# A change to a kernel

A Trainium2 kernel in raw Bass. Each change is traced through the code before it is run; then its result is given, and at the end why.

## The inputs

From the reference program:

~~~python
D_MODEL = 1024
BATCH = 1
SEQ = 256
DEPTH = 2
CTX_LEN = 256
GRID_W = 64
MLA_HEADS = 8
MLA_NOPE = 64
MLA_ROPE = 32
MLA_V = 64
MLA_QK = MLA_NOPE + MLA_ROPE
Q_LORA = 768
KV_LORA = 256
NA_HEADS = 8
NA_DIM = 64
NA_KH = 8
NA_KW = 16
D_FF = 4 * D_MODEL
N_BRANCH = 2
ROPE_BASE = 10000.0
ROPE_PAIRS = MLA_ROPE // 4
EPS = 1e-6
Q_BLOCK = 128
OFF_CQ = N_BRANCH * D_MODEL
OFF_CKV = OFF_CQ + Q_LORA
OFF_KR = OFF_CKV + KV_LORA
OFF_NA = OFF_KR + MLA_ROPE
IN_COLS = OFF_NA + 3 * NA_HEADS * NA_DIM
N_MEM = 256
GROUP_WIDTH = 512
D_MIX = 4 * GROUP_WIDTH
NORM_EPS = 1e-6
RET_HEADS = 4
RET_HEAD_DIM = 128
RET_CHUNK = 128
SSD_HEADS = 8
SSD_HEAD_DIM = 64
SSD_GROUPS = 2
SSD_STATE = 128
SSD_CONV = 4
SSD_CHUNK = 128
SSD_BC = SSD_GROUPS * SSD_STATE
SSD_CONV_DIM = GROUP_WIDTH + 2 * SSD_BC
SSD_NORM_GROUP = GROUP_WIDTH // SSD_GROUPS
DT_MIN = 1e-3
DT_MAX = 1e-1
A_INIT_MIN = 1.0
A_INIT_MAX = 16.0
SB_HEADS = 4
SB_HEAD_DIM = 128
SB_BLOCK = 128
MEM_HEADS = 4
MEM_HEAD_DIM = 128
def setup_inputs(seed=0):
    out = dict(first_inputs(seed))
    for name, value in second_inputs(seed + 1).items():
        if name != "x":
            out[name + "_2"] = value
    return out
def setup_inputs(seed=0):
    import zlib
    import numpy as np
    out = dict(_drawn_inputs(seed))
    spreads = {}
    factors = {'g_qa': 8.0,
     'g_mla_q': 8.0,
     'g_mla_k': 8.0,
     'g_na_q': 8.0,
     'g_na_k': 8.0,
     'rpb': 8.0,
     'pre_norm_g_2': 2.781,
     'post_norm_g_2': 4.782,
     'conv_b_2': 4.294,
     'd_skip_2': 200.0,
     'ssd_norm_g_2': 18.338,
     'mem_norm_g_2': 8.0}
    for name, (base, spread) in spreads.items():
        noise = np.random.default_rng([zlib.crc32(name.encode()), seed]).standard_normal(out[name].shape)
        drawn = base * np.exp(spread * noise) if base else spread * noise
        out[name] = jnp.asarray(drawn.astype(out[name].dtype))
    for name, factor in factors.items():
        out[name] = (out[name] * factor).astype(out[name].dtype)
    return out
~~~

## The kernel

This version passes the check below. Parts that the changes do not touch are left out, as marked.

~~~python
from contextlib import ExitStack
import numpy as np
import concourse.bass as bass
from concourse import mybir
F32 = mybir.dt.float32
ALU = mybir.AluOpType
ACT = mybir.ActivationFunctionType
AXX = mybir.AxisListType.X
P = 128
D, L, T, TC = 1024, 2, 256, 256
KT = D // P
TT = T + TC
QL, KVL, NH, NOPE, ROPE, VD = 768, 256, 8, 64, 32, 64
QK = NOPE + ROPE
ND = 64
# ... lines 16 to 20 left out
GRID, KW, KH = 64, 16, 8
# ... lines 22 to 44 left out
RAW = 3
# ... lines 46 to 54 left out
def weight_entries():
# ... lines 56 to 111 left out
    def projection(l, name, i=0):
        c0 = starts[name]
# ... lines 114 to 119 left out
    for l in range(L):
# ... lines 121 to 124 left out
        for n, i in enumerate(GATES):
            c0 = (O_RG, O_Z, O_SG, O_MG)[i // 4] + P * (i % 4)
# ... lines 127 to 148 left out
    return 1 if key[0] in SPLIT else 2 if key[0] in PLAIN2 else 3 if key[0] in SPLIT2 else None
# ... lines 150 to 162 left out
def ring_slots(chunks):
    out, small, held, big, pairs = [], {}, [], {}, {}
    for i, (entries, _) in enumerate(chunks):
        kd = kind(entries[0][0])
        new = not i or (kind(chunks[i - 1][0][0][0]) == 1) != (kd == 1)
        if new and kd == 1:
            big = {a: [small[b][1] for b in (2 * a, 2 * a + 1)] for a in range(RAW)}
            pairs = {0: held, 1: None}
            slot, pair = -1, 1
# ... lines 172 to 175 left out
        if kd == 1:
            slot, pair = (slot + 1) % RAW, 1 - pair
# ... lines 178 to 191 left out
def columns(sizes):
    at, out = 0, {}
    for name, n in sizes:
        out[name] = (at, at + n)
        at += n
    return out, at
PARAMS, NPARAMS = columns([
    ("c", 16), ("b_ada", 96), ("g_attn", 16), ("g_mlp", 16), ("g_qa", 12), ("g_kva", 4),
    ("g_mla_q", 2), ("g_mla_qr", 2), ("g_mla_k", 2), ("g_na_q", 2), ("g_na_k", 2),
    ("pre", 16), ("post", 16), ("mem", 16), ("dt_bias", 16), ("a_log", 16)])
CONST, NCONST = columns([("ident", P), ("ones", P), ("pair", P), ("rot", P), ("half", 2), ("eps", 1), ("one", 1),
                         ("cos", T), ("sin", T)])
CONST2, NCONST2 = columns([("gt", P), ("le", 2 * P), ("ge", P), ("causal", W2), ("strict", W2),
                           ("neg", W2), ("decay", 4 * W2), ("cos", T), ("sin", T), ("conv_w", 64), ("conv_b", 16), ("ssd", 8), ("d_skip", 8)])
def program(nc, dram, numbers):
    chunks, place = weight_chunks()
    ctx = ExitStack()
    with ctx:
        def sb(name, shape):
            return ctx.enter_context(nc.sbuf_tensor(name, shape, F32))
# ... lines 212 to 217 left out
        def signal(name, *key, by=1):
            s = sem(name)
            count[name] += by
            assert (name, *key) not in seen, (name, *key)
            seen[(name, *key)] = count[name]
            return s, by
        def event(name, *key):
            assert not numbers or (name, *key) in numbers, (name, *key)
            return sem(name), numbers.get((name, *key), 1)
        def buffers(ring_name, items):
            rings[ring_name], freed[ring_name] = items, [None] * len(items)
        def take(eng, ring_name, key, until, among=None):
            places = among or range(len(rings[ring_name]))
            s = places[turn.get((ring_name, among), 0) % len(places)]
            turn[ring_name, among] = turn.get((ring_name, among), 0) + 1
            if freed[ring_name][s] is not None:
                eng.wait_ge(*event(*freed[ring_name][s]))
            freed[ring_name][s] = until
            seen[("slot", ring_name, key)] = s
            return rings[ring_name][s]
        def chunk_used(i, *a):
# ... lines 239 to 244 stand in the diff
        ring_at = -(-nc.sbuf_base // 32) * 32
        ring = sb("ring", [P, RING, SLOT])
        h_at = ring_at + 4 * RING * SLOT
        h = sb("h", [P, KT, TT])
        wide_at = h_at + 4 * KT * TT
        wide = sb("wide", [P, 16384 + 2 * HALF])
# ... lines 251 to 257 stand in the diff
        cq_last = sb("cq_last", [P, TT])
        assert cq_last_at == rs_at + 4 * 3 * TT
# ... lines 260 to 266 stand in the diff
        gq = sb("gq", [P, 6])
        lowrank_at = -(-nc.sbuf_base // LINE) * LINE
        to_line = (lowrank_at - -(-nc.sbuf_base // 32) * 32) // 4
        if to_line:
            ctx.enter_context(nc.sbuf_tensor("to_line", [P, to_line], F32))
        lowrank = sb("lowrank", [P, 4096])
        assert nc.sbuf_base == lowrank_at + 4 * 4096
        yT_at = -(-nc.sbuf_base // 32) * 32
        yT_all = sb("yT", [P, KT * TT + 2 * HALF])
        yT = yT_all[:, 0:KT * TT].rearrange("p (k t) -> p k t", k=KT)
        prob_at = -(-nc.sbuf_base // 32) * 32
        prob_all = sb("prob", [P, AHEAD + 1, TT])
        probT = sb("probT", [P, 2, 4, T])
        stat = sb("stat", [P, 4, 4])
        c_rows = sb("c_rows", [P, 2, D])
        mod_sum = sb("mod_sum", [P, L, 2, 48])
        def part(name, shape, at):
            return nc.alloc_sbuf_tensor_at(name, shape, F32R, offset=at)
        w_parts = [part("w_parts0", [P, 2, SLOT], ring_at + 4 * RAW * SLOT), part("w_parts1", [P, 2, SLOT], h_at)]
        cq_tmp = part("cq_hi0", [P, 4, TT], tmp_at)
# ... lines 287 to 292 stand in the diff
        h_lo1 = part("h_lo1", [P, KT, TT], h_at)
        b_parts = part("b_parts", [P, 2, KT, TT], wide_at + 4 * 8192)
        b_high = [b_parts[:, 0, :, :], part("b_high1", [P, KT, TT], wide_at + 4 * 8192 - 4 * HALF)[:, :, :]]
        yg_hi = [part("yg_hi0", [P, KT, TT], wide_at), part("yg_hi1", [P, KT, TT], wide_at - 4 * HALF)]
        yg_lo = part("yg_lo", [P, KT, TT], lowrank_at)
        small = ring[:, 0:RAW, :].rearrange("p r (a s) -> p (r a) s", s=SMALL)
        small_lo = part("small_lo", [P, SMALL_RAW, SMALL], ring_at)
        small_hi = part("small_hi", [P, SMALL_HI, SMALL], ring_at + 4 * RAW * SLOT)
        h2_hi = part("h2_hi", [P, KT, T], wide_at + 4 * HALF)
        h2_lo = part("h2_lo", [P, KT, TT], h_at)[:, :, 0:T]
        y2_hi = part("y2_hi", [P, 16, T], yT_at + 4 * HALF)
# ... lines 304 to 322 left out
        buffers("sq", [sq_all[:, i, :] for i in range(4)])
# ... lines 324 to 326 left out
        krope = prob_all
        def p(name, l=None):
            a, b = PARAMS[name]
            n = (b - a) // L if l is not None else b - a
            return par[:, a + (l or 0) * n:a + (l or 0) * n + n]
        def mod(l, s):
            return mod_ctx[:, l, :] if s else p("b_ada", l)
        def c(name):
            return con[:, CONST[name][0]:CONST[name][1]]
        ident, ones, pair, eps, one = c("ident"), c("ones"), c("pair"), c("eps"), c("one")
        cq = lowrank[:, 0:3072].rearrange("p (k t) -> p k t", k=6)
        ckv = lowrank[:, 3072:4096].rearrange("p (k t) -> p k t", k=2)
        bias = lowrank[:, :].rearrange("p (q h k) -> p q h k", q=2, h=NH)
        yg = lowrank[:, :].rearrange("p (k t) -> p k t", k=KT)
        mq = wide[:, 0:4096].rearrange("p (h t) -> p h t", h=NH)
        mk = wide[:, 4096:8192].rearrange("p (h t) -> p h t", h=NH)
        nq = wide[:, 8192:10240].rearrange("p (h t) -> p h t", h=4)
        nk = wide[:, 10240:12288].rearrange("p (h t) -> p h t", h=4)
        product = probT[:, :, :, :].rearrange("p a k t -> p a (k t)")
# ... lines 346 to 433 left out
        def _(pe):
            used = {"chunk": -1, "open": set()}
            def next_bank(*key, until, among=None):
                return take(pe, "bank", key, until, among)
            def weights(*key):
# ... lines 439 to 443 left out
                slot = (small if slots[i][0] > 1 else ring)[:, slots[i][1], :]
# ... lines 445 to 469 left out
            def full(ins, *key, more=False):
                ins.then_inc(*signal("psum_full", *key))
                for piece in used["open"]:
                    seen[("chunk_used", *piece)] = ("psum_full", *key)
                if not more:
                    used["open"] = set()
            def half_full(ins, *key):
                i = place[key][0]
                ins.then_inc(*signal("half_used", *key))
# ... lines 479 to 487 left out
            def sum_squares(name, l, n, w, stationary=ones, among=None):
# ... lines 489 to 491 left out
                for k in range(max(0, n - 2), n):
                    if k == n - 1 or n <= 2:
                        pe.wait_ge(*event("squared", name, l, k))
# ... lines 495 to 497 left out
            def half_sum(name, l, a):
                ps = next_bank("ss", name, l, a, until=("rs_log", name, l, a))
                pe.wait_ge(*event("square_used", name, l, KT - 3, a))
                pe.matmul(ps[:, 0:T], ones, given("sq", (name, l, KT - 2))[:, cut[a]], start=True, stop=False)
                pe.wait_ge(*event("squared", name, l, KT - 1, a))
                mm = pe.matmul(ps[:, 0:T], ones, given("sq", (name, l, KT - 1))[:, cut[a]], start=False, stop=True)
                mm.then_inc(*signal("psum_full", "ss", name, l, a))
            def half_tile(done, n, a, hi, lo, *key):
                ps = next_bank(*key, n, a, until=(done, *key[1:], n, a))
                full(split_linear(ps[:, 0:T], (*key, n), hi[:, :, cut[a]], lo[:, :, cut[a]], None), *key, n, a,
                     more=(a, n) != (1, KT - 1))
            def closing_tiles(done, norm, nl, hi, lo, *key):
                half_tile(done, KT - 2, 0, hi, lo, *key)
                half_tile(done, KT - 1, 0, hi, lo, *key)
                half_tile(done, KT - 2, 1, hi, lo, *key)
# ... lines 513 to 518 stand in the diff
                s = given("sq", ((name, i), l, 0))
                pe.wait_ge(*event("squared", (name, i), l, 0))
                mm = pe.matmul(ps[0:QK, 0:w], ones[0:QK, 0:QK], s[0:QK, 0:w], start=True, stop=True)
                full(mm, "ss", (name, i), l)
            def rotate(key, rows, src, until, among=None):
                ps = next_bank(*key, until=until, among=among)
                mm = pe.matmul(ps[rows, 0:T], c("rot")[rows, rows], src, start=True, stop=True)
# ... lines 526 to 615 left out
            def first_norm():
# ... lines 617 to 624 left out
                for k in range(4):
                    pe.wait_ge(*event("squared", "n1", 0, k))
                    mm = pe.matmul(ps[:, 0:TT], ones, given("sq", ("n1", 0, k))[:, 0:TT], start=k == 0, stop=False)
                    mm.then_inc(*signal("square_summed", "n1", 0, k))
                turn_modulation(0, 5)
                pe.wait_ge(*event("square_used", "n1", 0, 5))
                pe.matmul(ps[:, 0:TT], ones, given("sq", ("n1", 0, 6))[:, 0:TT], start=False, stop=False)
                pe.wait_ge(*event("squared", "n1", 0, 7))
                full(pe.matmul(ps[:, 0:TT], ones, given("sq", ("n1", 0, 7))[:, 0:TT], start=False, stop=True), "ss", "n1", 0)
                modulation(0, 0)
                modulation(0, 1)
                turn_modulation(0, 0)
                turn_modulation(0, 1)
            pe.wait_ge(*event("con_in"))
            for l in range(L):
                t0 = q0(l)
                cw = TT - t0
                if l == 0:
                    pe.wait_ge(*event("silu_c"))
                    first_norm()
                banks = [next_bank("cq", l, i, until=(copied_by("cq", l), "cq", l, i)) for i in range(GROUP)]
                group_w = [split_weights(("cq", l, i)) for i in range(GROUP)]
                for k in range(KT):
# ... lines 648 to 1061 left out
        def _(sp):
            sp.dma_start(par[:, :], dram["par"]).then_inc(*signal("par_in", by=16))
            sp.dma_start(con[:, :], dram["con"]).then_inc(*signal("con_in", by=16))
            def first_chunk(j, after=None):
                if after is not None:
                    sp.wait_ge(*event(f"{'ada' if after in COLUMN_CHUNKS else 'rows'}_in{after}", after))
                name = f"ada_in{j}" if j in COLUMN_CHUNKS else f"rows_in{j}"
                sp.dma_start(ada[:, j, :, :], dram["ada"][j]).then_inc(*signal(name, j, by=16))
            def first_x(a, after):
                sp.wait_ge(*event(f"{'ada' if after in COLUMN_CHUNKS else 'rows'}_in{after}", after))
                half = slice(KT // 2 * a, KT // 2 * a + KT // 2)
                sp.dma_start(x[:, half, :], dram["x"][:, half, :]).then_inc(*signal(f"x_in{a}", by=16))
            at = [0]
            def weight_chunk(i):
                size = chunks[i][1]
                kd, slot, old, _, _ = slots[i]
# ... lines 1078 to 1083 left out
                sp.dma_start(to[:, slot, 0:size], dram["w"][at[0]:at[0] + P * size].rearrange("(p s) -> p s", p=P)).then_inc(*signal(loaded(i), i, by=16))
# ... lines 1085 to 1106 left out
        def _(pool):
            for l in range(L):
# ... lines 1109 to 1117 left out
                for j in range(ADA if l == 0 else 0):
# ... lines 1119 to 1122 left out
                    pool.dma_start(rows1[:, j % 2, :], dram["rows"][j]).then_inc(*signal(f"rows1_in{j % 2}", j, by=16))
# ... lines 1124 to 1130 left out
        def _(act):
            def rms(name, l, n, rows, w, used):
                r = take(act, "rs", (name, l), used)[0:rows, 0:w]
                act.wait_ge(*event("psum_full", "ss", name, l))
                act.activation(r, bank(("ss", name, l))[0:rows, 0:w], ACT.Ln, bias=eps[0:rows, :], scale=1.0 / n).then_inc(*signal("rs_log", name, l))
                act.wait_ge(*event("rs_log", name, l))
                act.activation(r, r, ACT.Exp, scale=-0.5).then_inc(*signal("rs", name, l))
            def square(name, l, k, n, src, rows=slice(0, P), kr=False):
# ... lines 1139 to 1145 left out
                act.activation(s[rows, 0:src.shape[-1]], src, ACT.Square).then_inc(*signal("squared", name, l, k))
            def half_square(name, l, k, a, done):
                s = take(act, "sq", (name, l, k), ("psum_full", "ss", name, l, 1)) if a == 0 else given("sq", (name, l, k))
                act.wait_ge(*event(*done, k, a))
                act.activation(s[:, cut[a]], x[:, k, cut[a]], ACT.Square).then_inc(*signal("squared", name, l, k, a))
            def half_rms(name, l, a, used):
                r = (take(act, "rs", (name, l), used) if a == 0 else given("rs", (name, l)))[:, cut[a]]
                act.wait_ge(*event("psum_full", "ss", name, l, a))
                act.activation(r, bank(("ss", name, l, a))[:, 0:T], ACT.Ln, bias=eps, scale=1.0 / D).then_inc(*signal("rs_log", name, l, a))
                act.wait_ge(*event("rs_log", name, l, a))
# ... lines 1156 to 1168 left out
            def copy_values(name, l, i, t, dst, src_key):
                act.wait_ge(*event("psum_full", *src_key))
                act.activation(dst, bank(src_key)[:, 0:dst.shape[-1]], ACT.Copy).then_inc(*signal("v_copied", name, l, i, t))
            def modulation(l, j):
                row = take(act, "tmp", ("ada", l, j), ("psum_full", "adaT", l, j))
                act.wait_ge(*event("psum_full", "ada", l, j))
                act.activation(row[0:2, 0:256], bank(("ada", l, j))[0:2, 0:256], ACT.Copy).then_inc(*signal("ada_copied", l, j))
            def first_square(k):
                until = ("square_summed", "n1", 0, k) if k < 4 else ("square_used", "n1", 0, max(k, 5) - 1) if k < 6 else ("psum_full", "ss", "n1", 0)
                s = take(act, "sq", ("n1", 0, k), until)
                act.activation(s, x[:, k, :], ACT.Square).then_inc(*signal("squared", "n1", 0, k))
            def softmax(tiles, per, between=None, spare=None):
                for i in range(len(tiles) + AHEAD):
                    if i >= AHEAD:
# ... lines 1183 to 1191 left out
                        act.activation(probT_pair[(i - AHEAD) // 4 % 2 if per == 4 else 0][:, hd % 2, 0:w // P, P * qt:P * qt + P],
                                           bank((g, "T", v))[:, 0:w].rearrange("p (k q) -> p k q", q=P), ACT.Copy).then_inc(*signal("probT", g, v))
# ... lines 1194 to 1208 left out
            def split_half(i, a):
                _, slot, _, pair, before = slots[i]
# ... lines 1211 to 1218 left out
                act.activation(w_parts[pair][:, 0, cols], ring[:, slot, cols], ACT.Copy).then_inc(*signal("w_hi", i, a))
            def split_weights(key, ahead=2, later=0):
                pieces, end = splits_until(split_next["at"], key, ahead, later)
                for i, a in pieces:
# ... lines 1223 to 1225 left out
                    _, slot, _, pair, before = slots[i]
# ... lines 1227 to 1231 left out
                    act.activation(small_hi[:, pair, 0:size], small[:, slot, 0:size], ACT.Copy).then_inc(*signal("w_hi", i))
# ... lines 1233 to 1237 left out
            for l in range(L):
# ... lines 1239 to 1247 left out
                def norm2():
                    rms("n2", l, D, P, cw, ("scaled", "n2", l, KT - 1))
                    for k in range(KT):
# ... lines 1251 to 1254 left out
                        for s in ((1, 0) if t0 == 0 else (0,)):
                            cols = slice((1 - s) * TC, (1 - s) * TC + TC)
                            ins = act.activation(h_hi2[l][:, k, cols], r[:, cols], ACT.Identity,
                                                 bias=mod(l, s)[:, 24 + k:25 + k])
                        ins.then_inc(*signal("h_hi", "n2", l, k))
                if l == 0:
                    for n in range(4):
                        act.wait_ge(*event("psum_full", "c_row", n))
                        act.activation(c_flat[:, 512 * n:512 * n + 512], bank(("c_row", n))[:, :], ACT.Copy).then_inc(*signal("c_row", n))
# ... lines 1264 to 1281 left out
                def high_h(j):
# ... lines 1283 to 1289 left out
                    for s in both:
                        cols = slice((1 - s) * TC, (1 - s) * TC + TC)
                        ins = act.activation(h_hi1[:, k, cols], h[:, k, cols], ACT.Identity, bias=mod(l, s)[:, k:k + 1])
                    ins.then_inc(*signal("h_hi", "n1", l, j))
# ... lines 1294 to 1302 left out
                def projected(name, i, n, c0):
                    split_weights((name, l, i), 3)
                    key = ((name, i), l, 0, 1) if n == 1 else (name, l, i, n)
                    if l and name in ("cq", "nq"):
                        act.wait_ge(*event("psum_full", name, l, i))
                        square(*key, bank((name, l, i))[:, 0:TT - c0])
                        act.activation(heads1[name][:, i, c0:TT], bank((name, l, i))[:, 0:TT - c0],
                                       ACT.Copy).then_inc(*signal("copied1", name, l, i))
# ... lines 1311 to 1316 stand in the diff
                    act.wait_ge(*event("normed", "cq", l, k))
                    act.activation(cq_hi[k][:, t0:TT], cq[:, k, t0:TT], ACT.Copy).then_inc(*signal("cq_hi", l, k))
                def projected_heads(name, c0, behind=None):
                    for i in range(5):
                        if name == "nk":
                            high_cq(i)
                        if i < 4:
                            projected(name, i, 1, c0)
# ... lines 1325 to 1374 left out
                for i in range(6):
# ... lines 1376 to 1382 left out
                    for a in range(2 if part_of == 0 else 0):
                        v = take(act, "sq", ("rope", 2 * g + a, l), ("q_added", l, 2 * g + a))
                        act.activation(v[:, 0:cw], ps, ACT.Square, scale=c("half")[:, a:a + 1]).then_inc(*signal("rope_squared", l, 2 * g + a))
# ... lines 1386 to 1411 left out
                for k in range(KT):
                    act.wait_ge(*event("y_copied", ("na", l), NH // 2 - 1))
                    act.activation(b_high[l][:, k, t0:TT], y_heads(k)[:, t0:TT], ACT.Copy).then_inc(*signal("b_hi", "y", l, k))
                def split_yg(n):
                    act.wait_ge(*event("yg", l, n))
                    act.activation(yg_hi[l][:, n, t0:TT], yg[:, n, t0:TT], ACT.Copy).then_inc(*signal("b_hi", "yg", l, n))
# ... lines 1418 to 1446 left out
                for g in range(NG):
                    for n in range(GT * g, GT * g + GT):
# ... lines 1449 to 1452 left out
                        act.activation(b_high[l][:, n % GT, t0:TT], r, ACT.Copy).then_inc(*signal("b_hi", "ff", l, g, n % GT))
# ... lines 1454 to 1462 left out
            def norm3(l):
# ... lines 1464 to 1473 left out
                for k in range(KT):
                    act.wait_ge(*event("h2", l, k))
                    act.activation(h2_hi[:, k, :], h2[:, k, :], ACT.Copy).then_inc(*signal("h2_hi", l, k))
            def memory_keys(l, i):
                act.wait_ge(*event("psum_full", "memk", l, i))
                act.activation(heads2["memk"][:, i, :], bank(("memk", l, i))[:, 0:T], ACT.Copy).then_inc(*signal("copied2", "memk", l, i))
# ... lines 1480 to 1485 left out
            for lw in range(L):
# ... lines 1487 to 1493 left out
                for name, *i in PROJ2:
# ... lines 1495 to 1507 left out
                    elif name == "dt":
                        act.wait_ge(*event("psum_full", "dt_row", l))
                        act.activation(dt_row[0:8, :], bank(("dt_row", l))[0:8, 0:T], ACT.Copy).then_inc(*signal("dt_row", l))
                        act.activation(delta[:, 5, 0:8], p("a_log", lw), ACT.Exp).then_inc(*signal("a_exp", l))
                    elif name in ("sq", "sk", "mq"):
                        act.wait_ge(*event("psum_full", name, l, i))
                        act.activation(heads2[name][:, i, :], bank((name, l, i))[:, 0:T], ACT.Copy,
                                           scale=float(P) ** -0.5 if name == "mq" else 1.0).then_inc(*signal("copied2", name, l, i))
                        if (name, i) == ("mq", 0):
# ... lines 1517 to 1519 left out
                            act.activation(delta[:, 3, :], delta[:, 2, :], ACT.Ln, bias=one).then_inc(*signal("dt_log", l))
# ... lines 1521 to 1525 left out
                def high_y(k):
                    act.wait_ge(*(event("mem_gated", ("memory", l), k - 12) if k > 11 else event("gated", l, k)))
                    act.activation(y2_hi[:, k, :], y2(k), ACT.Copy).then_inc(*signal("y2_hi", l, k))
# ... lines 1529 to 1560 left out
                def sb_softplus(hd):
# ... lines 1562 to 1566 left out
                    act.activation(s[:, 0:W2], s2[:, 0:W2], ACT.Ln, bias=one).then_inc(*signal("sb_log", l, hd))
# ... lines 1568 to 1576 left out
                def turn_x(j):
                    c, t = divmod(j, 2)
                    if lw + 1 == L:
                        act.wait_ge(*event("psum_full", "x_turn", j))
                        act.activation(x_turned[:, t, 512 * c:512 * c + 512], bank(("x_turn", j))[:, :],
                                       ACT.Copy).then_inc(*signal("x_turned", j))
# ... lines 1583 to 1662 left out
        def _(dve):
            steps = [0]
            def then(ins):
                steps[0] += 1
                ins.then_inc(*signal("vector_step", steps[0]))
                dve.wait_ge(*event("vector_step", steps[0]))
            def copy(name, l, i, dst, rows=slice(0, P)):
                dve.wait_ge(*event("psum_full", name, l, i))
                dve.tensor_copy(dst, bank((name, l, i))[rows, 0:dst.shape[-1]]).then_inc(*signal("copied", name, l, i))
            def add_square(name, l, k, w):
                s, before = (given("sq", (name, l, j))[:, 0:w] for j in (k, k - 1))
                dve.wait_ge(*event("squared", name, l, k))
                if k > 1:
                    dve.wait_ge(*event("square_used", name, l, k - 2))
                else:
                    dve.wait_ge(*event("squared", name, l, 0))
                dve.tensor_tensor(s, s, before, ALU.add).then_inc(*signal("square_used", name, l, k - 1))
            def scale_norm(name, l, k, dst, gain, rows, w, slot, last=True):
                dve.wait_ge(*event("rs", *slot))
                dve.scalar_tensor_tensor(dst, dst, gain, given("rs", slot)[rows, 0:w], ALU.mult, ALU.mult).then_inc(*signal("normed", name, l, k))
# ... lines 1683 to 1715 left out
            def split_half(i, a):
                _, slot, _, pair, _ = slots[i]
# ... lines 1718 to 1720 left out
                dve.tensor_tensor(w_parts[pair][:, 1, cols], ring[:, slot, cols],
                                  w_parts[pair][:, 0, cols].bitcast(F32), ALU.subtract).then_inc(*signal("w_lo", i, a))
            def split_weights(key, ahead=2, later=0):
                pieces, end = splits_until(split_next["at"], key, ahead, later)
                for i, a in pieces:
# ... lines 1726 to 1728 left out
                    _, slot, _, pair, _ = slots[i]
                    size = chunks[i][1]
                    dve.wait_ge(*event("w_hi", i))
                    dve.tensor_tensor(small_lo[:, slot, 0:size], small[:, slot, 0:size],
                                      small_hi[:, pair, 0:size].bitcast(F32), ALU.subtract).then_inc(*signal("w_lo", i))
                split_next["at"] = max(split_next["at"], end)
            def low_ff(k, src, cols, l, g):
                dve.wait_ge(*event("b_hi", "ff", l, g, k))
                dve.tensor_tensor(b_parts[:, 1, k, cols], src, b_high[l][:, k, cols].bitcast(F32),
                                  ALU.subtract).then_inc(*signal("b_lo", "ff", l, g, k))
            dve.wait_ge(*event("par_in"))
            dve.wait_ge(*event("c_exp"))
            then(dve.tensor_scalar(silc[:, 1, :], silc[:, 0, :], 1.0, None, ALU.add))
# ... lines 1742 to 1747 stand in the diff
                                        None, ALU.mult)
                if m % 4 == 3:
                    ins.then_inc(*signal("c_diag", m // 4))
            for i, (name, n) in enumerate((("g_mla_q", QK), ("g_na_q", ND), ("g_mla_qr", QK))):
                then(dve.tensor_scalar(gq[:, 2 * i:2 * i + 2], p(name), float(n) ** -0.5, None, ALU.mult))
# ... lines 1753 to 1760 left out
            def row_products(l, b, w):
# ... lines 1762 to 1764 left out
                for s in range(2):
                    ins = dve.scalar_tensor_tensor((product1 if l else product if b < 40 else product2)[:, s, :], w, 1.0, c_rows[:, s, :], ALU.mult, ALU.mult,
                                                   accum_out=mod_sum[:, l, s, b:b + 1])
                ins.then_inc(*signal("row_used", l, b))
            def row_modulation(b, n):
                cols = slice(b, b + n)
                dve.wait_ge(*event("row_used", 0, b + n - 1))
                for s in (1, 0):
                    ins = dve.tensor_tensor(mod(0, s)[:, cols], mod_sum[:, 0, s, cols], p("b_ada", 0)[:, cols], ALU.add)
                ins.then_inc(*signal("row_mod", b))
# ... lines 1775 to 1796 left out
            def modulation(l, j):
                a = bank(("adaT", l, j))[:, 0:4].rearrange("p (n s) -> p n s", s=2)
                dve.wait_ge(*event("psum_full", "adaT", l, j))
                for s in (1, 0):
                    ins = dve.tensor_tensor(mod(l, s)[:, 2 * j:2 * j + 2], a[:, :, s], p("b_ada", l)[:, 2 * j:2 * j + 2],
                                            ALU.add)
                ins.then_inc(*signal("mod", l, j))
# ... lines 1804 to 1806 left out
            for l in range(L):
                t0 = q0(l)
                cw = TT - t0
                def scale_h(j):
# ... lines 1811 to 1816 left out
                    for s in both:
                        cols = slice((1 - s) * TC, (1 - s) * TC + TC)
                        ins = dve.scalar_tensor_tensor(h[:, k, cols], x[:, k, cols], amp[:, 0, k, s:s + 1],
                                                       given("rs", ("n1", l))[:, cols], ALU.mult, ALU.mult)
                    ins.then_inc(*signal("scaled", "n1", l, j))
                def low_h(j):
                    k, _, both = streams(l)[j]
                    dve.wait_ge(*event("h_hi", "n1", l, j))
                    if l and j < KT:
                        if j == 0:
                            dve.wait_ge(*event("psum_full", "ff2", l - 1, NG - 1, KT - 1, 1))
                        dve.scalar_tensor_tensor(h_lo1[:, k, cut[0]], given("raw", ("n1", l, k))[:, cut[0]], mod(l, 0)[:, k:k + 1],
                                                 h_hi1[:, k, cut[0]].bitcast(F32), ALU.add,
                                                 ALU.subtract).then_inc(*signal("h_lo", "n1", l, j))
                        return
                    for s in both:
                        cols = slice((1 - s) * TC, (1 - s) * TC + TC)
                        ins = dve.scalar_tensor_tensor(h_lo1[:, k, cols], h[:, k, cols], mod(l, s)[:, k:k + 1],
                                                       h_hi1[:, k, cols].bitcast(F32), ALU.add, ALU.subtract)
                    ins.then_inc(*signal("h_lo", "n1", l, j))
                if l == 0:
# ... lines 1838 to 1842 left out
                    for k in (5, 6):
                        s, before = (given("sq", ("n1", 0, i)) for i in (k, k - 1))
                        dve.wait_ge(*event("squared", "n1", 0, k))
                        dve.wait_ge(*(event("squared", "n1", 0, 4) if k == 5 else event("square_used", "n1", 0, 4)))
# ... lines 1847 to 1856 left out
                def half_add(norm, nl, a):
                    s, before = (given("sq", (norm, nl, j))[:, cut[a]] for j in (KT - 2, KT - 3))
                    dve.wait_ge(*event("squared", norm, nl, KT - 2, a))
# ... lines 1860 to 1920 left out
                def projected(name, i, c0):
                    split_weights((name, l, i), 3)
                    if not (l and name in ("cq", "nq")):
                        copy(name, l, i, heads1[name][:, i, c0:TT])
                def scale_head(name, i, c0):
                    gain = gq[:, 2 + l:3 + l] if name == "nq" else p("g_na_k", l)
# ... lines 1927 to 1932 stand in the diff
                                      ALU.subtract).then_inc(*signal("cq_lo", l, k))
                def projected_heads(name, c0, behind=None):
                    for i in range(5):
                        if i < 4:
                            projected(name, i, c0)
                        if name == "nk":
# ... lines 1939 to 1944 stand in the diff
                            row_blocks(1)
                def projected_keys(behind=None):
                    projected("ckv", 0, 0)
                    if behind:
                        behind()
                    projected("ckv", 1, 0)
# ... lines 1951 to 2015 left out
                def add_rope(i):
                    v = given("sq", (("mq", i), l, 0))[:, 0:cw]
                    dve.wait_ge(*event("rope_squared", l, i))
                    dve.wait_ge(*event("squared", ("mq", i), l, 0))
                    dve.tensor_tensor(v, v, given("sq", ("rope", i, l))[:, 0:cw], ALU.add).then_inc(*signal("q_added", l, i))
# ... lines 2021 to 2064 left out
                def y_out(g, pair):
                    qcol, y0 = place_y[g[0]]
                    dve.wait_ge(*event("psum_full", g, "Y", pair))
                    dve.tensor_copy(y_heads(y0 + pair)[:, qcol:qcol + T], bank((g, "Y", pair))[:, 0:T]).then_inc(*signal("y_copied", g, pair))
# ... lines 2069 to 2085 left out
                for k in range(KT):
                    dve.wait_ge(*event("b_hi", "y", l, k))
                    ins = dve.tensor_tensor(b_parts[:, 1, k, t0:TT], y_heads(k)[:, t0:TT],
                                            b_high[l][:, k, t0:TT].bitcast(F32), ALU.subtract)
                    ins.then_inc(*(signal("b_lo", "y", l, k) if k < 4 else signal("b_lo", "y4", l, k - 4)))
                def low_yg(n):
                    dve.wait_ge(*event("b_hi", "yg", l, n))
                    dve.tensor_tensor(yg_lo[:, n, t0:TT], yg[:, n, t0:TT], yg_hi[l][:, n, t0:TT].bitcast(F32),
                                      ALU.subtract).then_inc(*signal("b_lo", "yg", l, n))
# ... lines 2095 to 2119 left out
                def residual(n, base, done, *key):
                    dve.wait_ge(*event("psum_full", *key))
                    for s in ((1, 0) if t0 == 0 else (0,)):
                        cols = slice((1 - s) * TC, (1 - s) * TC + TC)
                        ins = dve.scalar_tensor_tensor(
                            x[:, n, cols], bank(key)[:, cols.start - t0:cols.stop - t0],
                            mod(l, s)[:, base + n:base + n + 1], x[:, n, cols], ALU.mult, ALU.add)
                    ins.then_inc(*signal(done, *key[1:]))
# ... lines 2128 to 2144 left out
                def low_n2(k, a):
                    dve.wait_ge(*event("h_hi", "n2", l, k, a))
                    dve.scalar_tensor_tensor(h_parts[:, 1, k, cut[a]], given("raw", ("n2", l, k, a))[:, cut[a]],
                                             mod(l, a)[:, 24 + k:25 + k], h_hi2[l][:, k, cut[a]].bitcast(F32), ALU.add,
                                             ALU.subtract).then_inc(*signal("h_lo", "n2", l, k, a))
# ... lines 2150 to 2161 left out
                for k in range(KT + 1 if l else 0):
                    if k < KT:
                        r = take(dve, "raw", ("n2", l, k), ("h_lo", "n2", l, k))
                        for s in ((1, 0) if t0 == 0 else (0,)):
                            cols = slice((1 - s) * TC, (1 - s) * TC + TC)
                            ins = dve.scalar_tensor_tensor(
                                r[:, cols], x[:, k, cols], amp[:, 1, k, s:s + 1],
                                given("rs", ("n2", l))[:, cols.start - t0:cols.stop - t0], ALU.mult, ALU.mult)
                        ins.then_inc(*signal("scaled", "n2", l, k))
                    if k:
# ... lines 2172 to 2174 left out
                        for s in ((1, 0) if t0 == 0 else (0,)):
                            cols = slice((1 - s) * TC, (1 - s) * TC + TC)
                            ins = dve.scalar_tensor_tensor(h_parts[:, 1, v, cols], r[:, cols], mod(l, s)[:, 24 + v:25 + v],
                                                           h_hi2[l][:, v, cols].bitcast(F32), ALU.add, ALU.subtract)
                        ins.then_inc(*signal("h_lo", "n2", l, v))
# ... lines 2180 to 2216 left out
            def norm3(l):
                split_weights(("xbc", l - L, 1), 1)
                dve.wait_ge(*event("rs", "n3", l))
                for k in range(KT + 1):
# ... lines 2221 to 2223 left out
                    if k:
                        v = k - 1
                        dve.wait_ge(*event("h2_hi", l, v))
                        dve.tensor_tensor(h2_lo[:, v, :], h2[:, v, :], h2_hi[:, v, :].bitcast(F32),
                                          ALU.subtract).then_inc(*signal("h2_lo", l, v))
# ... lines 2229 to 2232 left out
            for lw in range(L):
# ... lines 2234 to 2242 left out
                for name, *i in PROJ2:
# ... lines 2244 to 2246 left out
                    if name == "xbc":
# ... lines 2248 to 2253 left out
                        for j in range(1, 4):
                            ins = dve.scalar_tensor_tensor(xbc[:, i, j:T], conv_in[:, i, 0:T - j], taps[:, 3 - j:4 - j],
                                                           xbc[:, i, j:T], ALU.mult, ALU.add)
                            then(ins) if j < 3 else ins.then_inc(*signal("conv", l, i))
# ... lines 2258 to 2309 left out
                def low_y(k):
                    dve.wait_ge(*event("y2_hi", l, k))
                    dve.tensor_tensor(y2_rest(k), y2(k), y2_hi[:, k, :].bitcast(F32), ALU.subtract).then_inc(*signal("y2_lo", l, k))
# ... lines 2313 to 2380 left out
                def ret_gated(hd):
                    dve.wait_ge(*event("rs", ("ret", hd), l))
                    dve.wait_ge(*event("squared", ("ret", hd), l, 0))
# ... lines 2384 to 2422 left out
                    dve.tensor_tensor(y2(12 + hd), bank((("memory", l), "Y", hd))[:, 0:T], gate[:, 12 + hd, :],
                                          ALU.mult).then_inc(*signal("mem_gated", ("memory", l), hd))
# ... lines 2425 to 2475 left out
def lay_out(a):
# ... lines 2477 to 2516 left out
    rows = T // GRID
# ... lines 2518 to 2527 left out
    rows = np.ascontiguousarray(np.stack([
# ... lines 2529 to 2535 left out
    return {"w": w, "post": post, "par": par, "rows": rows, "rows0": rows0, "ada": ada, "bias": bias, "mem": feature_major(a["mem_2"][0]),
            "x": feature_major(np.concatenate([a["ctx"][0], a["x"][0]])), **fixed}
def constants():
    i = np.arange(P)
    con = np.zeros((P, NCONST), np.float32)
    put = lambda arr, table, name, v, r=slice(0, P): arr.__setitem__((r, slice(*table[name])), v)
    put(con, CONST, "ident", np.eye(P))
    put(con, CONST, "ones", 1.0)
    put(con, CONST, "pair", (i[:, None] // 64 == i[None, :] // 64))
    rot = np.zeros((ROPE, ROPE))
    for b in (0, 16):
        for m in range(8):
            rot[b + m + 8, b + m] = -1.0
            rot[b + m, b + m + 8] = 1.0
    put(con, CONST, "rot", np.kron(np.eye(P // ROPE), rot))
    put(con, CONST, "half", (i[:, None] % 64 // ROPE == np.arange(2)[None, :]))
    put(con, CONST, "eps", EPS)
    put(con, CONST, "one", 1.0)
# ... lines 2554 to 2558 left out
    put(con, CONST, "cos", np.tile(np.cos(ang), (P // ROPE, 1)))
    put(con, CONST, "sin", np.tile(np.sin(ang), (P // ROPE, 1)))
# ... lines 2561 to 2576 left out
def kernel(**inputs):
# ... lines 2578 to 2585 left out
    _, numbers = build({})
# ... lines 2587 to 2591 left out
~~~

## The check

Each version is built for the chip and then run in the instruction-level simulator with its race detector on. The run must end, and the outputs must be finite and agree with the reference within bounds. A version can fail by a data race, a semaphore race, a deadlock, NaN or inf, wrong values, a read of memory that it has not written, or a refusal by the build. The simulator fills memory that was never written with NaN and refuses most reads of bytes that still belong to an earlier tile.

## Change 1, to the kernel above

~~~diff
--- before.py
+++ after.py
@@ -239,6 +239,10 @@
             return numbers.get(("chunk_used", i, *a), ("none",))
         def given(ring_name, key):
             return rings[ring_name][numbers.get(("slot", ring_name, key), 0)]
+        def square_part(key):
+            return sq_r[:, numbers.get(("slot", "sq", key), 0), :]
+        def two_sums(name, i, l):
+            return name in ("nq", "nk") and (i < 3 or (name == "nq" and l == 1))
         def bank(key):
             return given("bank", key)
         buffers("bank", [ctx.enter_context(nc.psum_tensor(f"bank{i}", [P, 512], F32)) for i in range(BANKS)])
@@ -251,7 +255,9 @@
         assert nc.sbuf_base == wide_at + 4 * (16384 + 2 * HALF)
         x_at = -(-nc.sbuf_base // 32) * 32
         x = sb("x", [P, KT, TT])
+        sq_at = -(-nc.sbuf_base // 32) * 32
         sq_all = sb("sq", [P, 4, TT])
+        assert nc.sbuf_base == sq_at + 4 * 4 * TT
         rs_at = -(-nc.sbuf_base // 32) * 32
         rs_all = sb("rs", [P, 3, TT])
         cq_last_at = -(-nc.sbuf_base // 32) * 32
@@ -260,7 +266,9 @@
         tmp_at = -(-nc.sbuf_base // 32) * 32
         tmp_all = sb("tmp", [P, 4, TT])
         par = sb("par", [P, NPARAMS])
+        con_at = -(-nc.sbuf_base // 32) * 32
         con = sb("con", [P, NCONST])
+        assert nc.sbuf_base == con_at + 4 * NCONST
         mod_ctx = sb("mod_ctx", [P, L, 48])
         amp = sb("amp", [P, 2, KT, 2])
         silc = sb("silc", [P, 3, 16])
@@ -287,6 +295,8 @@
         cq_hi = [cq_tmp[:, i, :] for i in range(4)] + [part("cq_hi4", [P, TT], prob_at + 4 * AHEAD * TT)[:, :],
                                                        part("cq_hi5", [P, TT], cq_last_at)[:, :]]
         cq_lo = part("cq_lo", [P, 6, TT], lowrank_at)
+        sq_r = part("sq_r", [P, 4, TT], sq_at)
+        pair_r = part("pair_r", [P, P], con_at + 4 * CONST["pair"][0])
         h_parts = part("h_parts", [P, 2, KT, TT], wide_at)
         h_hi2 = [h_parts[:, 0, :, :], part("h_hi2", [P, KT, TT], wide_at - 4 * HALF)[:, :, :]]
         h_hi1 = part("h_hi1", [P, KT, TT], yT_at)
@@ -513,6 +523,14 @@
                 half_sum(norm, nl, 0)
                 half_tile(done, KT - 1, 1, hi, lo, *key)
             def head_sum(name, i, l, w, among=None):
+                if two_sums(name, i, l):
+                    ps = next_bank("ss", (name, i), l, until=("rs_log", (name, i), l), among=among)
+                    pe.wait_ge(*event("pair_r"))
+                    pe.wait_ge(*event("square_hi", (name, i), l))
+                    pe.matmul(ps[:, 0:w], pair_r[:, :], square_part(((name, i), l, 1))[:, 0:w], start=True, stop=False)
+                    pe.wait_ge(*event("square_lo", (name, i), l))
+                    mm = pe.matmul(ps[:, 0:w], pair_r[:, :], square_part(((name, i), l, 0))[:, 0:w], start=False, stop=True)
+                    return full(mm, "ss", (name, i), l)
                 if name in ("nq", "nk"):
                     return sum_squares((name, i), l, 1, w, pair)
                 ps = next_bank("ss", (name, i), l, until=("rs_log", (name, i), l), among=among)
@@ -1311,6 +1329,11 @@
                     else:
                         act.wait_ge(*event("copied", name, l, i))
                         square(*key, heads1[name][:, i, c0:TT])
+                    if two_sums(name, i, l):
+                        take(act, "sq", ((name, i), l, 1), ("psum_full", "ss", (name, i), l))
+                        act.wait_ge(*event("squared", (name, i), l, 0))
+                        act.activation(square_part(((name, i), l, 1))[:, 0:TT - c0], given("sq", ((name, i), l, 0))[:, 0:TT - c0],
+                                       ACT.Copy).then_inc(*signal("square_hi", (name, i), l))
                 def head_rms(name, i, c0):
                     rms((name, i), l, ND, P, TT - c0, ("normed", (name, i), l, 0))
                 def high_cq(k):
@@ -1742,6 +1765,7 @@
             then(dve.reciprocal(silc[:, 0, :], silc[:, 1, :]))
             dve.tensor_tensor(silc[:, 2, :], silc[:, 0, :], p("c"), ALU.mult).then_inc(*signal("silu_c"))
             dve.wait_ge(*event("con_in"))
+            dve.tensor_copy(pair_r[:, :], pair).then_inc(*signal("pair_r"))
             dve.wait_ge(*event("silu_c"))
             for m in range(16):
                 ins = dve.tensor_scalar(c_diag[:, P * m:P * m + P], ident, silc[:, 2, 2 * (m % KT) + m // KT:2 * (m % KT) + m // KT + 1],
@@ -1927,6 +1951,11 @@
                     dve.wait_ge(*event("squared", (name, i), l, 0))
                     dve.wait_ge(*event(copied_by(name, l), name, l, i))
                     scale_norm((name, i), l, 0, heads1[name][:, i, c0:TT], gain, slice(0, P), TT - c0, ((name, i), l))
+                def low_square(name, i, w):
+                    dve.wait_ge(*event("square_hi", (name, i), l))
+                    dve.tensor_tensor(square_part(((name, i), l, 0))[:, 0:w], given("sq", ((name, i), l, 0))[:, 0:w],
+                                      square_part(((name, i), l, 1))[:, 0:w].bitcast(F32),
+                                      ALU.subtract).then_inc(*signal("square_lo", (name, i), l))
                 def low_cq(k):
                     dve.wait_ge(*event("cq_hi", l, k))
                     dve.tensor_tensor(cq_lo[:, k, t0:TT], cq[:, k, t0:TT], cq_hi[k][:, t0:TT].bitcast(F32),
@@ -1939,6 +1968,8 @@
                             low_cq(i)
                         if i and not (behind and i == 4):
                             scale_head(name, i - 1, c0)
+                        if two_sums(name, i, l) and i < 4:
+                            low_square(name, i, TT - c0)
                         if i == 1 and behind:
                             behind()
                         if i in (1, 3):
~~~

### Trace

1. Hunks in order.
- Helpers: `square_part` (float32r view of an `sq` slot) and `two_sums` (which heads are affected).
- `sq_at` plus an assert.
- `con_at` plus an assert.
- `sq_r` over `sq`, `pair_r` over the `pair` columns of `con`.
- PE `head_sum`: two float32r matmuls into one "ss" bank, with waits on `pair_r`, `square_hi`, `square_lo`.
- ACT `projected`: a second `sq` slot per head and a Copy into it.
- DVE: an in-place copy of `pair`.
- DVE: `low_square` defined.
- DVE: `low_square` called in `projected_heads`.

2. Layout asserts. `sq` is 4·4·512 = 8192 bytes, a multiple of 32. `con` has NCONST = 4·128+2+1+1+512 = 1028 columns, 4112 bytes, not a multiple of 32. Would `assert nc.sbuf_base == con_at + 4 * NCONST` fail through padding? Existing code computes `-(-nc.sbuf_base // 32) * 32` before allocations, and `to_line` subtracts that rounded base, just after `gq` of 24 bytes. That arithmetic treats `sbuf_base` as an unrounded end, with rounding at the next allocation. On that reading the assert holds. No SBUF is added; the parts are overlays.

3. `pair_r` offset: `CONST["pair"][0]` = 256, so 1024 bytes after `con_at`, and 128 columns wide. That covers exactly columns 256 to 383. `ident`, `ones` and `rot` are disjoint from it.

4. Who writes `pair_r` first? DVE `wait_ge(con_in)`, then `dve.tensor_copy(pair_r[:, :], pair)`. Source and destination are the same bytes, offset zero; the hazard the Trainium skill's VectorE page describes for the two-port mode is a shifted overlap, where port 1 overwrites elements still to be read. Here each element is replaced at its own address. Values are 0 and 1, exact in a reduced format.

5. Can PE read float32 `pair` while DVE rewrites it? One remaining float32 user is `sum_squares((name, i), l, 1, w, pair)`, reached for i = 3. Whichever of nq and nk comes first at l = 0, its heads 0, 1, 2 go through `pe.wait_ge(*event("pair_r"))` on the same queue before its head 3, provided heads are summed in order; the call lines are left out. `signal("pair_r")` fires once, so the value is 1.

6. Head trace, l = 0, nq, i = 0. ACT waits `copied`, `square(...)` takes a slot, say 0, and signals `squared`. Then `take(act, "sq", ((name, i), l, 1), ...)` gives slot 1; ACT waits `squared`, writes the rounded copy, signals `square_hi`. DVE waits `square_hi`, computes slot 0 minus slot 1 into slot 0, signals `square_lo`. PE reads slot 1 after `square_hi`, slot 0 after `square_lo`.
Does DVE overwrite slot 0 while ACT reads it? `square_hi` comes on completion of that read, so no. In-place subtraction keeps source and destination aligned. `square_hi` is also after `squared`, so DVE sees the square itself. No printed step reads slot 0 as the full square afterwards: `scale_head` only waits on `squared` and reads `rs`.

7. Slot release. The second slot has `until` = `("psum_full", "ss", (name, i), l)`, signalled by the second matmul. TensorE matmuls complete in program order, so the first matmul's read of slot 1 is over too. The first slot's `until` is in lines 1139 to 1145, left out. If it is that same event, both slots are safe.

8. Ring pressure: four slots, two per head. Could ACT wait on a sum that depends on ACT's own later work?
- i = 0: slots a, b. i = 1: slots c, d. i = 2 needs a, whose release is the sum of head 0.
- That sum needs `square_hi` 0, done, and `square_lo` 0, issued by DVE in its trip 0.
- DVE trip 1: `projected(1)`, then `scale_head(0)`, which waits `rs` 0 from ACT, then `low_square(1)`. `rs` 0 needs the sum of head 0 and ACT's `head_rms(0)`. ACT's position for that call is left out; it fits after `projected(1)`, whose takes wait only for slots older than this series.
- i = 3, l = 0: one slot, waiting on the sum of head 1. It needs `square_lo` 1, after `scale_head(0)`. No cycle.
- l = 1, nq, i = 3: two slots, both of head 1. `low_square(3)` follows `scale_head(2)`, which needs the sum of head 2, needing `low_square(2)` from the previous trip. No cycle.
- i = 4: `and i < 4` stops a call for a head that does not exist, though `two_sums("nq", 4, 1)` is true.

9. PE side: is a sum placed before work that DVE must do first? The sum of head i needs DVE trip i, whose `scale_head(i-1)` needs only the sum of head i-1. A PE order that puts the sum of head i just after or one projection behind projection i progresses. Since `head_sum(i)` was already needed before `scale_head(i)` in trip i+1, lagging by more than one projection could matter through banks or through the weights that the projections wait for. The exact order is left out.

10. nk adds `low_cq(i)` before these, waiting on `cq_hi`, which ACT issues in `high_cq(i)` before `projected(i)`. It needs `normed cq` only, nothing from the new slots.

11. Layer 1 nq: `square` reads PSUM after `psum_full`, then heads1 is copied; the hi copy follows on ACT. Widths are `TT - c0` on ACT and DVE alike. PE uses the caller's `w`, left out, as its old sum did over the same square.

12. Operands. Both matmuls have float32r stationary and moving operands, each written through a float32r view by ACT or DVE, and `start=True` then `start=False, stop=True` to one bank of at most 512 float32 columns, one 2 KiB bank. The "ss" bank is released at `rs_log`, after ACT's Ln has read it. The new path passes `among`, which the old one dropped for nq and nk; either choice goes through `take` with its own wait.

13. Numerics: hi plus rounded remainder times exact 0/1 weights keeps nearly the full square, and the sum feeds a norm. No visible loss.

14. Semaphores: `square_hi` is raised by ACT only, `square_lo` and `pair_r` by DVE only, each in queue order, and keys are unique per (name, i, l). Three more semaphores; the total in use is not printed.

15. Weighing. No printed line shows a failure. The riskiest access is DVE's in-place overwrite of the square, closed by `dve.wait_ge(*event("square_hi", (name, i), l))`. The main remaining risk is a hang from doubled `sq` use against the unprinted PE and ACT order; a failing `con` assert ranks after it. A pass is expected.

Verdict before the run: it passes the check (chance of passing: 77 in 100).

### Result

The version read memory that it had not written, or went out of bounds.

~~~text
RuntimeError: Attempt to read data for sbuf tensor con (id: 15) accessed memory that's potentially conflicting with
  - pair_r_56 (line 292, 
~~~

## Trying a fix

A read through `con`, the tensor with id 15, met bytes that belong to `pair_r`. Line 292 is the allocation in `part`; the message is cut after it, so the reader is not named. `CONST["pair"]` covers columns 256 to 383 of `con`, and the new `dve.tensor_copy(pair_r[:, :], pair)` writes those bytes through `pair_r`. From then on they are no longer `con`'s. Yet head 3 of nk, and of nq at layer 0, fails `two_sums` and goes to `sum_squares((name, i), l, 1, w, pair)`, where `pair` is still a slice of `con`. Step 5 settled only the order of that read. Later readers must use `pair_r`, viewed as float32, after its write. Redefining `pair` serves every user of that name and needs no space, unlike a separate tensor.

~~~diff
--- before.py
+++ after.py
@@ -344,5 +344,5 @@
         def c(name):
             return con[:, CONST[name][0]:CONST[name][1]]
-        ident, ones, pair, eps, one = c("ident"), c("ones"), c("pair"), c("eps"), c("one")
+        ident, ones, pair, eps, one = c("ident"), c("ones"), pair_r[:, :].bitcast(F32), c("eps"), c("one")
         cq = lowrank[:, 0:3072].rearrange("p (k t) -> p k t", k=6)
         ckv = lowrank[:, 3072:4096].rearrange("p (k t) -> p k t", k=2)
@@ -655,4 +655,5 @@
                 turn_modulation(0, 1)
             pe.wait_ge(*event("con_in"))
+            pe.wait_ge(*event("pair_r"))
             for l in range(L):
                 t0 = q0(l)
@@ -1766,5 +1767,5 @@
             dve.tensor_tensor(silc[:, 2, :], silc[:, 0, :], p("c"), ALU.mult).then_inc(*signal("silu_c"))
             dve.wait_ge(*event("con_in"))
-            dve.tensor_copy(pair_r[:, :], pair).then_inc(*signal("pair_r"))
+            dve.tensor_copy(pair_r[:, :], con[:, slice(*CONST["pair"])]).then_inc(*signal("pair_r"))
             dve.wait_ge(*event("silu_c"))
             for m in range(16):
~~~

The one remaining read of those bytes through `con` is the copy itself, before its write, as `low_cq` already does with `cq` and `cq_lo`. Every use of `pair` then reads its owner, and the early PE wait orders them all; the copy likely needs nothing from PE. No space or semaphore is added. The risk left is a second fault that this one hid: a left-out reader of stale `sq` rows written through `sq_r`, or a hang over `sq` slots. Chance of passing: 77 in 100.

The patched version passed the check.

The run bears out that the refused read went through the name `pair`, though it does not single out head 3; the in-place copy still reads `con` and passes. The matrix bytes and their addresses stay the same, so the patch mainly quiets the check; it was not run on a chip. The early PE wait, not tested alone, may be more order than needed. "Later readers must use `pair_r`" is too strong: a separate allocation would likely serve as well. "The one remaining read" and "orders them all" guess at left-out lines.

## Why change 1 failed

The check's stated rule, as the message applies it, decides this: the copy made these bytes `pair_r`'s, and a later read of them through `con` was refused although the values were equal. Before the change, one DMA filled `con` and no printed line wrote it again, so every reader of `pair` used the name under which the bytes had been written.

On a chip, likely only the checker objects (not run): the bytes hold 0 and 1 before and after, and the code itself reads float32r results through `.bitcast(F32)`.

The trace in hindsight. The verdict before the run was wrong. Step 5 found the likely reader, `sum_squares((name, i), l, 1, w, pair)` for i = 3, but asked only whether it is ordered after the rewrite. Being ordered after is what exposes it. Step 4 treated the in-place copy as a port and value question and never asked whose bytes they become. The copy's own read of `con` was not the fault: the patched version keeps it and passes.

The printed check's rule, set beside `c("pair")`, the new `part("pair_r", ...)` and the i = 3 path, pointed to the refusal beforehand, though the call for i = 3 is in left-out lines. The contrast with `sq_r` was also printed: ACT's `Square` rewrites an `sq` slot under `sq` before `low_square` reads it there, whereas `con` is loaded once.

Step 15's "No printed line shows a failure" is therefore false, and its ranking put a hang and the `con` assert first. Its "The riskiest access is DVE's in-place overwrite of the square" is false too: the refused access was a read of `con`. The run got as far as a refused data read, so that assert did not stop it.

To carry over. When a change lays a second tensor over part of another and writes it there, list every later read of those bytes under the old name with no write under that name in between: this simulator refuses most such reads, and ordering and equal values do not make those acceptable.
